# A change to a kernel

A Trainium2 kernel in Tile for eight cores. Each change is traced through the code before it is run; then its result is given, and at the end why.

## The inputs

From the reference program:

~~~python
D_MODEL = 1024
BATCH = 1
SEQ = 256
DEPTH = 1
N_HEADS_ATTN = 8
HEAD_DIM = 64
ATTN_WIDTH = N_HEADS_ATTN * HEAD_DIM
MOBA_BLOCK = 256
MOBA_TOPK = 3
Q_CHUNK = 32
ROPE_THETA = 500000.0
ROT_DIM = HEAD_DIM // 4
CONV_WIDTH = 512
CONV_K = 3
N_BRANCH = 2
IN_COLS = 3 * ATTN_WIDTH + 3 * CONV_WIDTH + N_BRANCH * D_MODEL
N_GROUPS = 4
EXPERTS_PER_GROUP = 8
N_EXPERTS = N_GROUPS * EXPERTS_PER_GROUP
TOPK_IN_GROUP = 2
D_EXPERT = 512
MOE_BLOCK = 128
N_MOD = 6
EPS = 1e-6
kernel_name = "hybrid_moba_shortconv_hmoe_block"
_drawn_inputs = setup_float32
def setup_float32(seed: int = 0) -> dict:
    key = jax.random.key(0)
    ks = jax.random.split(key, 24)
    L, D = DEPTH, D_MODEL
    f32 = jnp.float32
    nrm = lambda k, shape, s: jax.random.normal(k, shape, f32) * s
    return {
        "x": nrm(ks[0], (BATCH, SEQ, D), 1.0),
        "c": nrm(ks[1], (BATCH, D), 1.0),
        "w_ada": nrm(ks[2], (L, D, N_MOD * D), 0.5 * D ** -0.5),
        "b_ada": nrm(ks[3], (L, N_MOD * D), 0.02),
        "g_norm1": 1.0 + nrm(ks[4], (L, D), 0.02),
        "g_norm2": 1.0 + nrm(ks[5], (L, D), 0.02),
        "w_in": nrm(ks[6], (L, D, IN_COLS), D ** -0.5),
        "g_q": 1.0 + nrm(ks[7], (L, HEAD_DIM), 0.02),
        "g_k": 1.0 + nrm(ks[8], (L, HEAD_DIM), 0.02),
        "conv_w": nrm(ks[9], (L, CONV_K, CONV_WIDTH), CONV_K ** -0.5),
        "conv_b": nrm(ks[10], (L, CONV_WIDTH), 0.02),
        "w_pa": nrm(ks[11], (L, ATTN_WIDTH, D), ATTN_WIDTH ** -0.5),
        "w_pb": nrm(ks[12], (L, CONV_WIDTH, D), CONV_WIDTH ** -0.5),
        "w_o": nrm(ks[13], (L, D, D), D ** -0.5),
        "w_rg": nrm(ks[14], (L, D, N_GROUPS), D ** -0.5),
        "b_rg": nrm(ks[15], (L, N_GROUPS), 0.01),
        "w_re": nrm(ks[16], (L, D, N_EXPERTS), D ** -0.5),
        "b_re": nrm(ks[17], (L, N_EXPERTS), 0.01),
        "w1": nrm(ks[18], (L, N_EXPERTS, D, D_EXPERT), D ** -0.5),
        "w3": nrm(ks[19], (L, N_EXPERTS, D, D_EXPERT), D ** -0.5),
        "w2": nrm(ks[20], (L, N_EXPERTS, D_EXPERT, D), D_EXPERT ** -0.5),
    }
def setup_float32(seed=0):
    import zlib
    import numpy as np
    out = dict(_drawn_inputs(seed))
    spreads = {}
    factors = {'g_norm1': 5.427,
     'g_norm2': 27.151,
     'g_q': 64.0,
     'g_k': 64.0,
     'conv_b': 54.474,
     'b_rg': 200.0,
     'b_re': 64.0}
    for name, (base, spread) in spreads.items():
        noise = np.random.default_rng([zlib.crc32(name.encode()), seed]).standard_normal(out[name].shape)
        drawn = base * np.exp(spread * noise) if base else spread * noise
        out[name] = __import__('jax').numpy.asarray(drawn.astype(out[name].dtype))
    for name, factor in factors.items():
        out[name] = (out[name] * factor).astype(out[name].dtype)
    return out
def setup_inputs():
    return {k: jnp.asarray(v).astype(jnp.bfloat16) for k, v in setup_float32(0).items()}
~~~

## The kernel

This version passes the check below. Parts that the changes do not touch are left out, as marked.

~~~python
import numpy as np
import concourse.bass as bass
import concourse.tile as tile
from concourse import mybir
ALL = ("core_a", "core_b", "hbm")
BF = mybir.dt.bfloat16
F16 = mybir.dt.float16
F32 = mybir.dt.float32
AF = mybir.ActivationFunctionType
ALU = mybir.AluOpType
AX = mybir.AxisListType
EPS = 1e-6
CAP = 32
PIECES = ((0, 512), (512, 256), (768, 256))
WIN = 6
ET = mybir.EngineType
ENGINES = (ET.Pool, ET.Activation, ET.PE, ET.DVE, ET.SP)
GROUPS = [list(range(8))]
def input_shard_spec():
    return {
        "w_ada": (None, None, ALL),
        "b_ada": (None, ALL),
# ... lines 23 to 32 left out
    }
def _const_tables():
    p = np.arange(128)
    pos = np.arange(256, dtype=np.float32)
    inv = (np.float32(500000.0) ** (-np.arange(0, 16, 2, dtype=np.float32) / np.float32(16))).astype(np.float32)
    ang = pos[:, None] * inv[None, :]
    cos, sin = np.cos(ang).astype(np.float32), np.sin(ang).astype(np.float32)
    c4 = np.repeat(cos.reshape(2, 128, 1, 8), 2, axis=2).transpose(1, 0, 2, 3).reshape(128, 32)
    s4 = np.repeat(sin.reshape(2, 128, 1, 8), 2, axis=2).transpose(1, 0, 2, 3).reshape(128, 32)
    jcol = (p % 32 + 1).astype(np.float32)[:, None]
    iota = np.broadcast_to(np.arange(1, 33, dtype=np.float32)[None], (128, 32))
    return np.ascontiguousarray(np.concatenate([c4, s4, jcol, iota], axis=1).astype(np.float32))
def kernel(tc, ins, outs):
# ... lines 46 to 50 left out
    with (tc.sbuf_pool(name="sb", bufs=1) as sb, tc.psum_pool(name="ps", bufs=4) as ps,
          tc.psum_pool(name="ph", bufs=4) as ph):
        def T(shape, dt, name):
            return sb.tile(shape, dt, name=name)
        early = tc.sbuf_pool(name="early", bufs=1)
        early_p = early.__enter__()
        def TE(shape, dt, name):
            return early_p.tile(shape, dt, name=name)
        def P(shape, dt, name):
            return ps.tile(shape, dt, name=name, tag="bank")
        def PH(shape, dt, name):
            return ph.tile(shape, dt, name=name, tag="hold")
        class Ordered:
            def __init__(self, engine):
                self.engine = engine
            def __getattr__(self, name):
                f = getattr(self.engine, name)
                def call(*args, **kwargs):
                    i = f(*args, **kwargs)
                    self.last = tc.keep_in_program_order(i)
                    return i
                return call
        sp = Ordered(nc.sync)
        dma = sp.dma_start
        vec = Ordered(nc.vector)
        act = Ordered(nc.scalar)
        pool = nc.gpsimd
        pe = Ordered(nc.tensor)
        mm = pe.matmul
        tr = pe.transpose
        def after(i, j):
            tc.add_manual_dep(i.ins, j.ins.name,
                              mybir.DependencyInfo(mybir.DependencyClass.Sync, mybir.DependencyReason.DATA),
                              reason="order of loads")
        def pow2(m):
            vec.tensor_scalar(m, m, 1e-30, None, op0=ALU.max)
            vec.tensor_scalar(m.bitcast(mybir.dt.int32), m.bitcast(mybir.dt.int32), 0x7F800000, None, op0=ALU.bitwise_and)
        act.preload_act_table_set("natural_log_exp_and_others")
        rows = T([14, 128], BF, "rows")
        rowsg = T([16, 128], BF, "rowsg")
        xt = TE([128, 2, 1024], BF, "xt")
        wada = TE([128, 8, 768], BF, "wada")
        wada_v = ins["w_ada"][0].rearrange("(k p) c -> p k c", p=128)
        win = TE([128, 8, 640], BF, "win")
        win_v = ins["w_in"][0].rearrange("(k p) c -> p k c", p=128)
        grow = T([1, 128], BF, "grow")
        crow = T([4, 128], BF, "crow")
        con = T([128, table.shape[1]], F32, "con")
        wro = T([128, 36], BF, "wro")
        wr = T([128, 8, 36], BF, "wr")
        def load_win64(j):
            return dma(out=win[:, :, 64 * j:64 * j + 64], in_=win_v[:, :, bass.ds(pid * 64 + 512 * j, 64)])
        def load_wada(i):
            return dma(out=wada[:, 2 * i:2 * i + 2, :], in_=wada_v[:, 2 * i:2 * i + 2, :])
        dma(out=xt[:, 0, :], in_=ins["x"][0, 0:128, :])
# ... lines 106 to 121 left out
        dma(out=crow[3:4, 64:128], in_=ins["conv_b"][0:1, :])
        identf = T([128, 128], F32, "identf")
        identb = T([128, 128], BF, "identb")
        identh = T([128, 128], F16, "identh")
        idown = T([128, 16], BF, "idown")
        pool.memset(identf[:], 0.0)
        pool.affine_select(out=identf[:], in_=identf[:], compare_op=ALU.not_equal, fill=1.0, base=0,
                           pattern=[[-1, 128]], channel_multiplier=1)
        vec.tensor_copy(identb[:], identf[:])
        vec.tensor_copy(identh[:], identf[:])
        vec.tensor_copy(idown[:], identf[:, bass.ds(pid * 16, 16)])
        trib = T([128, 128], BF, "trib")
        pool.memset(trib[:], 0.0)
        pool.affine_select(out=trib[:], in_=trib[:], compare_op=ALU.is_ge, fill=-1e30, base=0,
                           pattern=[[-1, 128]], channel_multiplier=1)
        UO = T([128, 256], BF, "UO")
        pool.memset(UO[:], 1.0)
        pool.affine_select(out=UO[:, 0:128], in_=UO[:, 0:128], compare_op=ALU.is_ge, fill=0.0, base=0,
                           pattern=[[1, 128]], channel_multiplier=-1)
        onesb = T([128, 128], BF, "onesb")
        pool.memset(onesb[:], 1.0)
        onesf = T([128, 32], F32, "onesf")
        pool.memset(onesf[:], 1.0)
        epsc = T([128, 1], F32, "epsc")
        pool.memset(epsc[:], EPS)
        X = T([32, 32, 32], BF, "X")
        pool.tensor_copy(X[:], identf[0:32, 0:32].unsqueeze(2).to_broadcast([32, 32, 32]))
        u = T([128, 258], F32, "u")
        pool.memset(u[64:128, 0:2], 0.0)
        Wc = T([128, 8, 256], BF, "Wc")
        mod_s = T([128, 6], F32, "mod_s")
        mod = T([128, 8, 6], F32, "mod")
        yas = T([16, 4, 256], BF, "yas")
        yb2 = T([128, 256], F16, "yb2")
        ybs = T([16, 1032], F16, "ybs")
        YAB = T([128, 2, 1032], F16, "YAB")
        YA = YAB[:, 0, 0:1024].bitcast(BF)
        YB = YAB[:, 1]
        PP = T([128, 4, 8, 130], F16, "PP")
        part = [PP[:, i] for i in range(2)]
        PR = [PP[:, 2 + i] for i in range(2)]
        FR = [T([128, 8, 128], F32, "FR%d" % i) for i in range(2)]
        h2t = T([32, 1024], BF, "h2t")
        x1t = T([32, 1024], BF, "x1t")
        cw = T([32, 36], F32, "cw")
        H2 = T([128, 2, 1024], BF, "H2")
        CW = T([128, 2, 36], F32, "CW")
        X1S = T([128, 2, 128], BF, "X1S")
        NP = range(len(PIECES))
        ys = [T([128, w], BF, "ys%d" % n) for n, (_, w) in enumerate(PIECES)]
        YR = [T([128, 8, w // 8], BF, "YR%d" % n) for n, (_, w) in enumerate(PIECES)]
        os_ = [T([128, 2, w // 8], BF, "os%d" % n) for n, (_, w) in enumerate(PIECES)]
        OA = [T([128, 2, 8, w // 8], BF, "OA%d" % n) for n, (_, w) in enumerate(PIECES)]
        L = slice(0, 64)
        H = slice(64, 128)
        with tc.collective(replica_groups=GROUPS,
                           shared_outs=[t[:] for t in (mod, wr, H2, CW, X1S, *FR, *YR, *OA)] + [YA, YB, *PR],
                           sems=16) as cc:
            s_mod, s_w, s_b, s_a, s_p0, s_p1, s_h, s_c, s_x, s_y0, s_y1, s_y2, s_o0, s_o1, s_o2, s_f = cc.sems
            bc = cc.remote_dma_broadcast_einops
            colp = P([128, 14], BF, "colp")
            tr(colp[:], rows[:], identb[0:14, 0:14])
            cols = T([128, 30], F32, "cols")
            vec.tensor_copy(cols[:, 0:14], colp[:])
            th = T([128, 8], F32, "th")
            act.activation(th[:], cols[:, 0:8], AF.Exp, scale=-1.0)
            vec.tensor_scalar(th[:], th[:], 1.0, None, op0=ALU.add)
            vec.reciprocal(th[:], th[:])
            sc = T([128, 8], F16, "sc")
            vec.tensor_mul(sc[:], cols[:, 0:8], th[:])
            ss = T([128, 2], F32, "ss")
            rst = T([128, 2], F32, "rst")
            xn = TE([128, 2, 1024], F16, "xn")
            tp = [PH([128, 4, 256], F16, "tp%d" % g) for g in range(2)]
            for t in range(2):
                act.activation(Wc[:, 0:4, :].rearrange("p a b -> p (a b)"), xt[:, t, :], AF.Square, accum_out=ss[:, t:t + 1])
                act.activation(rst[:, t:t + 1], ss[:, t:t + 1], AF.Ln, scale=1.0 / 1024, bias=epsc[:])
                act.activation(rst[:, t:t + 1], rst[:, t:t + 1], AF.Exp, scale=-0.5)
                vec.tensor_scalar(xn[:, t, :], xt[:, t, :], rst[:, t:t + 1], None, op0=ALU.mult)
            modp = P([128, 6], F32, "modp")
            def modp_mm(k):
                for i in range(6):
                    m = mm(modp[:, i:i + 1], lhsT=wada[:, k, 128 * i:128 * i + 128], rhs=sc[:, k:k + 1],
                           start=(k == 0 and i == 0), stop=(k == 7), skip_group_check=True)
                return m
            def x_tr(t):
                for k in range(8):
                    tr(tp[k // 4][:, k % 4, 128 * t:128 * t + 128], xn[:, t, 128 * k:128 * k + 128], identh[:])
            modp_mm(0)
            modp_mm(1)
# ... lines 212 to 219 left out
            vec.tensor_add(mod_s[:], modp[:], cols[:, 8:14])
            i1 = bc(mod[:], mod_s[:], remote_sem=s_mod, repeat="R p f -> S p R f")
            iw = bc(wr[:], wro[:], remote_sem=s_w, repeat="R p f -> S p R f")
            after(dma(out=con[:], in_=con_d[:]), gate)
            for j in (5, 4):
                load_win64(j)
            for j in (1, 0):
                dma(out=win[:, :, 384 + 128 * j:512 + 128 * j],
                    in_=win_v[:, :, bass.ds(pid * 128 + 3072 + 1024 * j, 128)])
            wpab = T([128, 2, 4, 128], BF, "wpab")
            dma(out=wpab[:, 1], in_=ins["w_pb"][0].rearrange("(q a) c -> q a c", a=4))
            brow = T([1, 36], BF, "brow")
            dma(out=brow[:, 0:4], in_=ins["b_rg"][0:1, :])
            dma(out=brow[:, 4:36], in_=ins["b_re"][0:1, :])
            dma(out=wpab[:, 0], in_=ins["w_pa"][0].rearrange("(q a) c -> q a c", a=4))
            wo = T([128, 8, 128], BF, "wo")
            last = [dma(out=wo[:], in_=ins["w_o"][0].rearrange("p (k c) -> p k c", c=128))]
            def wload(out_, in_):
                i = dma(out=out_, in_=in_)
                if len(last) >= WIN:
                    after(i, last[-WIN])
                last.append(i)
            W1 = T([128, 4, 8, 512], BF, "W1")
            W3 = T([128, 4, 8, 512], BF, "W3")
            for (W, nm) in ((W1, "w1"), (W3, "w3")):
                for e in range(4):
                    v = ins[nm][0, e].rearrange("(k p) f -> p k f", p=128)
                    for i in range(8):
                        wload(W[:, e, i], v[:, i])
            c4 = con[:, 0:32]
# ... lines 250 to 253 left out
            for k in range(8):
                for h in range(2):
                    mm(xoT_p[:, k, 16 * h:16 * h + 16], lhsT=xt[:, h, 128 * k:128 * k + 128],
                       rhs=idown[:], start=(k == 0 and h == 0), stop=True, skip_group_check=True)
            xoT = T([128, 8, 32], F32, "xoT")
            act.copy(xoT[:], xoT_p[:])
            colg = P([128, 16], BF, "colg")
            tr(colg[:], rowsg[:], identb[0:16, 0:16])
            vec.tensor_copy(cols[:, 14:30], colg[:])
            grp = P([128, 128], F32, "grp")
            mm(grp[:], lhsT=onesb[0:1, :], rhs=grow[:], start=True, stop=True)
            grb = T([128, 2, 64], F32, "grb")
            act.copy(grb[:], grp[:].rearrange("p (a d) -> p a d", a=2))
            cc.wait_inc(s_mod, i1, acquire=[mod[:]])
            modf = mod[:].rearrange("p r f -> p (r f)")
            A1 = T([128, 8], F32, "A1")
            vec.scalar_tensor_tensor(A1[:], modf[:, 8:16], 1.0, cols[:, 14:22], op0=ALU.add, op1=ALU.mult)
            hT = TE([128, 8, 256], F16, "hT")
            KO = (0, 4, 1, 5, 2, 6, 3, 7)
            for k in KO:
                if k >= 4:
                    act.activation(hT[:, k, :], tp[k // 4][:, k % 4, :], AF.Identity, scale=A1[:, k:k + 1], bias=modf[:, k:k + 1])
                else:
                    vec.tensor_scalar(hT[:, k, :], tp[k // 4][:, k % 4, :], A1[:, k:k + 1], modf[:, k:k + 1],
                                      op0=ALU.mult, op1=ALU.add)
            A2 = T([128, 8], F32, "A2")
            vec.scalar_tensor_tensor(A2[:], modf[:, 32:40], 1.0, cols[:, 22:30], op0=ALU.add, op1=ALU.mult)
# ... lines 281 to 287 left out
            for k in range(8):
                for (a_, j) in ((0, 0), (1, 2)):
                    mm(cvx[H, a_, :], lhsT=win[:, k, 192 + 64 * j:256 + 64 * j], rhs=hT[:, k, :],
                       start=(k == 0 and a_ == 0), stop=(k == 7), skip_group_check=True)
            qk_ps = qkvp[:, :, 0:128].rearrange("p t (a d) -> p t a d", a=2)
            sq = T([128, 2, 2, 64], F32, "sq")
            act.activation(sq[:], qk_ps, AF.Square)
            qg = T([128, 2, 2, 64], F32, "qg")
            vec.tensor_mul(qg[:], qk_ps, grb[:].unsqueeze(1).to_broadcast([128, 2, 2, 64]))
            qss = T([128, 4], F32, "qss")
            vec.tensor_reduce(qss[:], sq[:].rearrange("p t a d -> p (t a) d"), axis=AX.X, op=ALU.add)
            rq = T([128, 2, 2], F32, "rq")
            rqf = rq[:].rearrange("p t a -> p (t a)")
# ... lines 301 to 304 left out
            rb = T([128, 4, 2, 8], F32, "rb")
            c4v = c4.rearrange("p (f d) -> p f d", f=4).unsqueeze(2).to_broadcast([128, 4, 2, 8])
            s4v = s4.rearrange("p (f d) -> p f d", f=4).unsqueeze(2).to_broadcast([128, 4, 2, 8])
            vec.tensor_mul(ra[:], q16, c4v)
            vec.tensor_mul(rb[:], q16, s4v)
            vec.tensor_sub(q16[:, :, 0, :], ra[:, :, 0, :], rb[:, :, 1, :])
            vec.tensor_add(q16[:, :, 1, :], ra[:, :, 1, :], rb[:, :, 0, :])
            kr = T([128, 2, 64], F32, "kr")
            vec.tensor_mul(kr[:], qg[:, :, 1, :], rq[:, :, 1:2].to_broadcast([128, 2, 64]))
            rq8 = T([128, 2], F32, "rq8")
            vec.tensor_scalar(rq8[:], rq[:, :, 0], 0.125, None, op0=ALU.mult)
            xbs = T([128, 256], F32, "xbs")
            act.copy(xbs[H], cvx[H, 0, :])
            ccp = P([128, 4], BF, "ccp")
            tr(ccp[H, :], crow[:, 64:128], identb[0:4, 0:4])
            cc4 = T([128, 4], F32, "cc4")
            vec.tensor_copy(cc4[H], ccp[H])
            qT_p = P([64, 256], F32, "qT_p")
            kT_p = P([64, 256], F32, "kT_p")
            for t in range(2):
                tr(qT_p[:, 128 * t:128 * t + 128], qg[:, t, 0, :], identf[:])
            for t in range(2):
                tr(kT_p[:, 128 * t:128 * t + 128], kr[:, t, :], identf[:])
            qT = T([64, 256], F32, "qT")
            kT = T([64, 256], F32, "kT")
            act.copy(qT[:], qT_p[:])
            vec.tensor_copy(kT[:], kT_p[:])
            scp = P([128, 3, 128], F32, "scp")
            mm(scp[:, 0, :], lhsT=identb[:], rhs=trib[:], start=True, stop=False, skip_group_check=True)
            mm(scp[:, 2, :], lhsT=identb[:], rhs=trib[:], start=False, stop=False, skip_group_check=True)
            mm(scp[:, 0, :], lhsT=qT[:, 0:128], rhs=kT[:, 0:128], start=False, stop=True, skip_group_check=True)
            mm(scp[:, 1:3, :], lhsT=qT[:, 128:256], rhs=kT[:], start=False, stop=True, skip_group_check=True)
            y0 = T([128, 256], F32, "y0")
            yb = T([128, 256], F32, "yb")
            vec.tensor_mul(u[H, 2:258], cvx[H, 1, :], xbs[H])
            vec.tensor_scalar(y0[H], u[H, 2:258], cc4[H, 2:3], cc4[H, 3:4], op0=ALU.mult, op1=ALU.add)
            vec.scalar_tensor_tensor(y0[H], u[H, 1:257], cc4[H, 1:2], y0[H], op0=ALU.mult, op1=ALU.add)
            vec.scalar_tensor_tensor(y0[H], u[H, 0:256], cc4[H, 0:1], y0[H], op0=ALU.mult, op1=ALU.add)
            for k in range(8):
                mm(cvb[H], lhsT=win[:, k, 256:320], rhs=hT[:, k, :], start=(k == 0), stop=(k == 7))
            gtp = PH([128, 2, 256], F32, "gtp")
            for j in (1, 0):
                for k in range(8):
                    mm(gtp[:, j, :], lhsT=win[:, k, 384 + 128 * j:512 + 128 * j], rhs=hT[:, k, :],
                       start=(k == 0 and j == 1), stop=(k == 7), skip_group_check=True)
            early.__exit__(None, None, None)
            late = tc.sbuf_pool(name="late", bufs=1, reuse_waits="tile")
            late_p = late.__enter__()
            W2 = late_p.tile([128, 4, 4, 1024], BF, name="W2")
            for (c0, cw_) in PIECES:
                for f2 in range(2):
                    for e in range(4):
                        v = ins["w2"][0, e].rearrange("(k p) f -> p k f", p=128)
                        for i in range(cw_ // 256):
                            wd = 2 // (cw_ // 256)
                            wload(W2[:, e, 2 * f2 + wd * i:2 * f2 + wd * i + wd, c0:c0 + cw_], v[:, 2 * f2 + wd * i:2 * f2 + wd * i + wd, c0:c0 + cw_])
            vsb = T([128, 2, 64], BF, "vsb")
            act.copy(vsb[:], qkvp[:, :, 128:192])
            nmx = T([128, 2], F32, "nmx")
            vec.tensor_reduce(nmx[:, 0:1], scp[:, 0, :], axis=AX.X, op=ALU.max, negate=True)
            vec.tensor_reduce(nmx[:, 1:2], scp[:, 1:3, :].rearrange("p a k -> p (a k)"), axis=AX.X, op=ALU.max, negate=True)
            vec.tensor_mul(nmx[:], nmx[:], rq8[:])
            pex = T([128, 3, 128], F32, "pex")
            den = T([128, 2], F32, "den")
            pn = T([128, 3, 128], BF, "pn")
            act.activation(pex[:, 0, :], scp[:, 0, :], AF.Exp, scale=rq8[:, 0:1], bias=nmx[:, 0:1], accum_out=den[:, 0:1])
            act.activation(pex[:, 1:3, :], scp[:, 1:3, :], AF.Exp, scale=rq8[:, 1:2], bias=nmx[:, 1:2], accum_out=den[:, 1:2])
            vec.tensor_mul(yb[H], y0[H], cvb[H])
            ysc = T([128, 2], F32, "ysc")
            vec.tensor_reduce(ysc[H, 0:1], yb[H], axis=AX.X, op=ALU.max, apply_absolute_value=True)
            pow2(ysc[H, 0:1])
            vec.reciprocal(ysc[H, 1:2], ysc[H, 0:1])
            vec.tensor_scalar(yb2[H], yb[H], ysc[H, 1:2], None, op0=ALU.mult)
            ysp = P([16, 4], F32, "ysp")
            for a in range(4):
                mm(ysp[:, a:a + 1], lhsT=identf[H, 64 + a:128:4], rhs=ysc[H, 0:1], start=True, stop=True)
            ybp = [P([16, 2, 256], F32, "ybp%d" % i) for i in range(2)]
            for a in range(4):
                mm(ybp[a // 2][:, a % 2, :], lhsT=identh[H, 64 + a:128:4], rhs=yb2[H], start=True, stop=True)
            act.copy(ybs[:, 1024:1032].bitcast(F32), ysp[:])
            for i in range(2):
                act.copy(ybs[:, 512 * i:512 * i + 512], ybp[i][:].rearrange("p a t -> p (a t)"))
            ib = bc(YB, ybs[:], remote_sem=s_b, repeat="R p f -> S (R p) f")
            vec.reciprocal(den[:], den[:])
            vec.tensor_scalar(pn[:, 0, :], pex[:, 0, :], den[:, 0:1], None, op0=ALU.mult)
            vec.tensor_scalar(pn[:, 1:3, :], pex[:, 1:3, :], den[:, 1:2], None, op0=ALU.mult)
            pT_p = P([128, 3, 128], BF, "pT_p")
            for b in range(3):
                tr(pT_p[:, b, :], pn[:, b, :], identb[:])
            pT = T([128, 3, 128], BF, "pT")
            vec.tensor_copy(pT[:], pT_p[:])
            for i in range(2):
                yap = P([16, 2, 256], F32, "yap")
                for a in (2 * i, 2 * i + 1):
                    v0, v1 = (vsb[:, t, a:64:4] for t in range(2))
                    mm(yap[:, a % 2, 0:128], lhsT=v0, rhs=pT[:, 0, :], start=True, stop=True)
                    mm(yap[:, a % 2, 128:256], lhsT=v0, rhs=pT[:, 1, :], start=True, stop=False)
                    mm(yap[:, a % 2, 128:256], lhsT=v1, rhs=pT[:, 2, :], start=False, stop=True)
                (act.copy if i == 0 else vec.tensor_copy)(yas[:, 2 * i:2 * i + 2, :], yap[:])
            ia = bc(YA, yas[:].rearrange("p a t -> p (a t)"), remote_sem=s_a, repeat="R p f -> S (R p) f")
            gt = T([128, 2, 256], F32, "gt")
            for j in (1, 0):
# ... lines 407 to 411 left out
            vec.tensor_copy(wrf[:], wr[:])
            browf = T([1, 36], F32, "browf")
            vec.tensor_copy(browf[:], brow[:])
            shb = T([128, 8, 32], F32, "shb")
            vec.tensor_copy(shb[:], modf[:, 24:32].unsqueeze(2).to_broadcast([128, 8, 32]))
            lbp = P([32, 36], F32, "lbp")
            for k in range(8):
                mm(lbp[:], lhsT=shb[:, k, :], rhs=wrf[:, k, :], start=(k == 0), stop=False)
            mm(lbp[:], lhsT=onesf[0:1, :], rhs=browf[:], start=False, stop=True)
            lb = T([32, 36], F32, "lb")
            act.copy(lb[:], lbp[:])
            cc.wait_inc(s_b, ib, acquire=[YB])
            wpbs = T([128, 4, 128], BF, "wpbs")
            vec.tensor_mul(wpbs[:], wpab[:, 1], YB[:, 1024:1032].bitcast(F32).unsqueeze(2).to_broadcast([128, 4, 128]))
            pb = P([128, 256], F32, "pb")
            for a in range(4):
                mm(pb[:], lhsT=wpbs[:, a, :], rhs=YB[:, 256 * a:256 * a + 256], start=(a == 0), stop=(a == 3))
            mb = T([128, 256], F32, "mb")
            mbh = T([128, 256], BF, "mbh")
            mbl = T([128, 256], BF, "mbl")
            ma = T([128, 256], BF, "ma")
            vec.tensor_mul(mb[:], gt[:, 1, :], pb[:])
            vec.tensor_copy(mbh[:], mb[:])
            vec.tensor_sub(mbl[:], mb[:], mbh[:])
            cc.wait_inc(s_a, ia, acquire=[YA])
            pa = P([128, 256], F32, "pa")
            for a in range(4):
                mm(pa[:], lhsT=wpab[:, 0, a, :], rhs=YA[:, 256 * a:256 * a + 256], start=(a == 0), stop=(a == 3))
            vec.tensor_mul(ma[:], gt[:, 0, :], pa[:])
            ip = []
            ga1 = modf[:, 16:24]
            gs = T([128, 8], F32, "gs")
            for g in range(2):
                pps = []
                for k in range(4 * g, 4 * g + 4):
                    if k % 2 == 0:
                        pp = PH([128, 2, 256], F32, "pp")
                        pps.append(pp)
                    for (i, m_) in enumerate((mbh, mbl)):
                        mm(pp[:, k % 2, :], lhsT=wo[:, k, :], rhs=m_[:], start=(k % 2 == 0 and i == 0), stop=False,
                           skip_group_check=True)
                    if k % 2 == 1:
                        for k_ in (k - 1, k):
                            mm(pp[:, k_ % 2, :], lhsT=wo[:, k_, :], rhs=ma[:], start=False, stop=True, skip_group_check=True)
                K = slice(4 * g, 4 * g + 4)
                pm = T([128, 4], F32, "pm%d" % g)
                psc = T([128, 2], F32, "psc%d" % g)
                for i in range(2):
                    vec.tensor_reduce(pm[:, 2 * i:2 * i + 2], pps[i][:], axis=AX.X, op=ALU.max, apply_absolute_value=True)
                vec.tensor_mul(pm[:], pm[:], ga1[:, K])
                vec.tensor_reduce(psc[:, 0:1], pm[:], axis=AX.X, op=ALU.max, apply_absolute_value=True)
                pow2(psc[:, 0:1])
                vec.reciprocal(psc[:, 1:2], psc[:, 0:1])
                vec.tensor_scalar(gs[:, K], ga1[:, K], psc[:, 1:2], None, op0=ALU.mult)
                pool.tensor_copy(part[g][:, :, 128:130].bitcast(F32), psc[:, 0:1].unsqueeze(2).to_broadcast([128, 8, 1]))
                for k4 in range(4):
                    k = 4 * g + k4
                    dst_ = part[g][:, :, 32 * k4:32 * k4 + 32].rearrange("p s (h i) -> p s h i", h=2)
                    src_ = pps[k4 // 2][:, k4 % 2, :].rearrange("p (h s i) -> p s h i", h=2, s=8)
                    if k4 < 2:
                        act.activation(dst_, src_, AF.Copy, scale=gs[:, k:k + 1])
                    else:
                        vec.tensor_scalar(dst_, src_, gs[:, k:k + 1], None, op0=ALU.mult)
                ip.append(bc(PR[g], part[g], remote_sem=(s_p0, s_p1)[g], rearrange="R p S f -> S p R f"))
            wra = T([128, 8, 36], F32, "wra")
            vec.tensor_mul(wra[:], wrf[:], A2[:].unsqueeze(2).to_broadcast([128, 8, 36]))
            g2T_p = P([8, 128], F32, "g2T_p")
            tr(g2T_p[:], modf[:, 40:48], identf[:])
            g2T = T([8, 128], F32, "g2T")
            act.copy(g2T[:], g2T_p[:])
            g2r = T([128, 1024], F32, "g2r")
            for g in range(2):
                g2p = P([128, 512], F32, "g2p")
                for k4 in range(4):
                    mm(g2p[:, 128 * k4:128 * k4 + 128], lhsT=identf[0:8, 4 * g + k4:4 * g + k4 + 1].to_broadcast([8, 128]), rhs=g2T[:], start=True, stop=True)
                act.copy(g2r[:, 512 * g:512 * g + 512], g2p[:])
            x1 = T([128, 8, 32], F32, "x1")
            ub = T([128, 8, 32], BF, "ub")
            sq2 = T([128, 8, 32], F32, "sq2")
            s2p = P([32, 1], F32, "s2p")
            lgp = P([32, 36], F32, "lgp")
            h2p = PH([32, 1024], BF, "h2p")
            x1p = PH([32, 1024], BF, "x1p")
            x1b = T([128, 8, 32], BF, "x1b")
            for g in range(2):
                cc.wait_inc((s_p0, s_p1)[g], ip[g], acquire=[PR[g]])
                K = slice(4 * g, 4 * g + 4)
                xk = x1[:, K].rearrange("p k t -> p (k t)")
                for r in range(8):
                    vec.scalar_tensor_tensor(xk, PR[g][:, r, 0:128], PR[g][:, r, 128:130].bitcast(F32),
                                             xk if r else xoT[:, K].rearrange("p k t -> p (k t)"), op0=ALU.mult, op1=ALU.add)
                act.activation(sq2[:, K], x1[:, K], AF.Square)
                vec.tensor_mul(ub[:, K], x1[:, K], A2[:, K].unsqueeze(2).to_broadcast([128, 4, 32]))
                for k in range(4 * g, 4 * g + 4):
                    mm(lgp[:], lhsT=x1[:, k, :], rhs=wra[:, k, :], start=(k == 0), stop=(k == 7))
                for k in range(4 * g, 4 * g + 4):
                    mm(s2p[:], lhsT=sq2[:, k, :], rhs=onesf[:, 0:1], start=(k == 0), stop=(k == 7))
                for k in range(4 * g, 4 * g + 4):
                    tr(h2p[:, 128 * k:128 * k + 128], ub[:, k, :], identb[:])
            rs2 = cw[:, 35:36]
            act.activation(rs2, s2p[:], AF.Ln, scale=1.0 / 1024, bias=epsc[0:32, :])
            act.activation(rs2, rs2, AF.Exp, scale=-0.5)
            lg = T([32, 36], F32, "lg")
            vec.scalar_tensor_tensor(lg[:], lgp[:], rs2, lb[:], op0=ALU.mult, op1=ALU.add)
            act.copy(h2t[:], h2p[:])
            ngm = T([32, 1], F32, "ngm")
            gm = T([32, 1], F32, "gm")
            vec.tensor_reduce(gm[:], lg[:, 0:4], axis=AX.X, op=ALU.max)
            vec.tensor_scalar(ngm[:], gm[:], -1.0, None, op0=ALU.mult)
            gmask = T([32, 4], F32, "gmask")
            vec.tensor_scalar(gmask[:], lg[:, 0:4], gm[:], -1e30, op0=ALU.is_lt, op1=ALU.mult)
            gex = T([32, 4], F32, "gex")
            act.activation(gex[:], lg[:, 0:4], AF.Exp, bias=ngm[:], accum_out=cw[:, 34:35])
            vec.tensor_add(cw[:, 0:32].rearrange("p (g e) -> p g e", g=4), lg[:, 4:36].rearrange("p (g e) -> p g e", g=4),
                           gmask[:].unsqueeze(2).to_broadcast([32, 4, 8]))
            top = T([32, 8], F32, "top")
            vec.max(out=top[:], in_=cw[:, 0:32])
            vec.tensor_copy(cw[:, 32:34], top[:, 0:2])
            ih = ic = ix = 0
            hq = [slice(16 * h, 16 * h + 16) for h in range(2)]
            for h in range(2):
                ic += bc(CW[:, h, :], cw[hq[h], :], remote_sem=s_c, repeat="R p f -> S (R p) f")
            for h in range(2):
                ih += bc(H2[:, h, :], h2t[hq[h], :], remote_sem=s_h, repeat="R p f -> S (R p) f")
            act.copy(x1b[:], x1[:])
            for k in range(8):
                tr(x1p[:, 128 * k:128 * k + 128], x1b[:, k, :], identb[:])
            x1v = x1t[:].rearrange("p (s d) -> p s d", s=8)
            act.copy(x1v[:, :, 0:64], x1p[:, 0:512].rearrange("p (s d) -> p s d", s=8))
            act.copy(x1v[:, :, 64:128].rearrange("p s (a d) -> p s a d", a=2),
                     x1p[:, 512:1024].rearrange("p (a s d) -> p s a d", a=2, s=8))
            for h in range(2):
# ... lines 544 to 591 left out
            for i in loads:
                if i.ins.engine in before:
                    tc.add_manual_dep(i.ins, before[i.ins.engine].ins.name,
# ... lines 595 to 629 left out
            sl = late_p.tile([128, 512], F32, name="sl")
# ... lines 631 to 634 left out
            for f2 in range(2):
                F = slice(256 * f2, 256 * f2 + 256)
# ... lines 637 to 647 left out
            s_y, s_o = (s_y0, s_y1, s_y2), (s_o0, s_o1, s_o2)
            def down(n):
                c0, w = PIECES[n]
                yp = PH([128, w], F32, "yp%d" % n)
                for f in range(4):
                    for e in range(4):
                        mm(yp[32 * e:32 * e + 32, :], lhsT=hidT[:, f, 32 * e:32 * e + 32],
                           rhs=W2[:, e, f, c0:c0 + w], start=(f == 0), stop=(f == 3))
                vec.tensor_mul(ys[n][:], yp[:], g2r[:, c0:c0 + w])
                iy[n] = bc(YR[n][:], ys[n][:].rearrange("p (s d) -> p s d", s=8), remote_sem=s_y[n],
                           rearrange="R p S f -> S p R f")
            def combine(n):
                c0, w = PIECES[n]
                cc.wait_inc(s_y[n], iy[n], acquire=[YR[n][:]])
# ... lines 662 to 672 left out
            with tc.If(over > CAP):
# ... lines 674 to 676 left out
                HT = YAB[:].rearrange("p a b -> p (a b)")[:, 0:2048].bitcast(BF).rearrange("p (k t) -> p k t", k=8)
# ... lines 678 to 730 left out
~~~

## The check

Each version is built for the chip and then run in the instruction-level simulator with its race detector on. The run must end, and the outputs must be finite and agree with the reference within bounds. A version can fail by a data race, a semaphore race, a deadlock, NaN or inf, wrong values, a read of memory that it has not written, or a refusal by the build. The simulator fills memory that was never written with NaN and refuses most reads of bytes that still belong to an earlier tile. Tile gives a tile its slot at its first write; tiles of one tag take their slots in the order in which the code first writes them, while other ready work may be reordered; a deadlock over slots is found when the kernel is built.

## Change 1, to the kernel above

~~~diff
--- before.py
+++ after.py
@@ -83,7 +83,6 @@
                               mybir.DependencyInfo(mybir.DependencyClass.Sync, mybir.DependencyReason.DATA),
                               reason="order of loads")
         def pow2(m):
-            vec.tensor_scalar(m, m, 1e-30, None, op0=ALU.max)
             vec.tensor_scalar(m.bitcast(mybir.dt.int32), m.bitcast(mybir.dt.int32), 0x7F800000, None, op0=ALU.bitwise_and)
         act.preload_act_table_set("natural_log_exp_and_others")
         rows = T([14, 128], BF, "rows")
@@ -149,15 +148,17 @@
         u = T([128, 258], F32, "u")
         pool.memset(u[64:128, 0:2], 0.0)
         Wc = T([128, 8, 256], BF, "Wc")
+        st = T([128, 6], F32, "st")
+        pool.memset(st[:], 0.0)
         mod_s = T([128, 6], F32, "mod_s")
         mod = T([128, 8, 6], F32, "mod")
         yas = T([16, 4, 256], BF, "yas")
         yb2 = T([128, 256], F16, "yb2")
-        ybs = T([16, 1032], F16, "ybs")
-        YAB = T([128, 2, 1032], F16, "YAB")
+        ybs = T([16, 1044], F16, "ybs")
+        YAB = T([128, 2, 1044], F16, "YAB")
         YA = YAB[:, 0, 0:1024].bitcast(BF)
         YB = YAB[:, 1]
-        PP = T([128, 4, 8, 130], F16, "PP")
+        PP = T([128, 4, 8, 128], F16, "PP")
         part = [PP[:, i] for i in range(2)]
         PR = [PP[:, 2 + i] for i in range(2)]
         FR = [T([128, 8, 128], F32, "FR%d" % i) for i in range(2)]
@@ -234,6 +235,16 @@
             dma(out=wpab[:, 0], in_=ins["w_pa"][0].rearrange("(q a) c -> q a c", a=4))
             wo = T([128, 8, 128], BF, "wo")
             last = [dma(out=wo[:], in_=ins["w_o"][0].rearrange("p (k c) -> p k c", c=128))]
+            mg = T([128, 4, 32], BF, "mg")
+            mgs = T([128, 2, 512], BF, "mgs")
+            def halve(src, dst, scratch, n):
+                while n > 64:
+                    h_ = n // 2
+                    pool.tensor_tensor(scratch[..., 0:h_], src[..., 0:h_], src[..., h_:n], op=ALU.abs_max)
+                    src, n = scratch, h_
+                pool.tensor_tensor(dst, src[..., 0:32], src[..., 32:64], op=ALU.abs_max)
+            halve(wpab[:].rearrange("p b a c -> p b (a c)"), mg[:, 0:2, :], mgs[:, :, 0:256], 512)
+            halve(wo[:].rearrange("p k c -> p (k c)"), mg[:, 2, :], mgs[:].rearrange("p a b -> p (a b)"), 1024)
             def wload(out_, in_):
                 i = dma(out=out_, in_=in_)
                 if len(last) >= WIN:
@@ -360,6 +371,8 @@
                             wload(W2[:, e, 2 * f2 + wd * i:2 * f2 + wd * i + wd, c0:c0 + cw_], v[:, 2 * f2 + wd * i:2 * f2 + wd * i + wd, c0:c0 + cw_])
             vsb = T([128, 2, 64], BF, "vsb")
             act.copy(vsb[:], qkvp[:, :, 128:192])
+            halve(vsb[:].rearrange("p t d -> p (t d)"), mg[:, 3, :], mgs[:, 0, :], 128)
+            vec.tensor_reduce(st[:, 5:6], modf[:, 16:24], axis=AX.X, op=ALU.max, apply_absolute_value=True)
             nmx = T([128, 2], F32, "nmx")
             vec.tensor_reduce(nmx[:, 0:1], scp[:, 0, :], axis=AX.X, op=ALU.max, negate=True)
             vec.tensor_reduce(nmx[:, 1:2], scp[:, 1:3, :].rearrange("p a k -> p (a k)"), axis=AX.X, op=ALU.max, negate=True)
@@ -371,17 +384,24 @@
             act.activation(pex[:, 1:3, :], scp[:, 1:3, :], AF.Exp, scale=rq8[:, 1:2], bias=nmx[:, 1:2], accum_out=den[:, 1:2])
             vec.tensor_mul(yb[H], y0[H], cvb[H])
             ysc = T([128, 2], F32, "ysc")
-            vec.tensor_reduce(ysc[H, 0:1], yb[H], axis=AX.X, op=ALU.max, apply_absolute_value=True)
+            vec.tensor_reduce(st[H, 4:5], yb[H], axis=AX.X, op=ALU.max, apply_absolute_value=True)
+            vec.tensor_scalar(ysc[H, 0:1], st[H, 4:5], 1e-30, None, op0=ALU.max)
             pow2(ysc[H, 0:1])
             vec.reciprocal(ysc[H, 1:2], ysc[H, 0:1])
             vec.tensor_scalar(yb2[H], yb[H], ysc[H, 1:2], None, op0=ALU.mult)
-            ysp = P([16, 4], F32, "ysp")
+            vec.tensor_reduce(st[:, 0:4], mg[:], axis=AX.X, op=ALU.max)
+            stp = P([6, 128], F32, "stp")
+            tr(stp[:], st[:], identf[:])
+            smx = T([6, 1], F32, "smx")
+            vec.tensor_reduce(smx[:], stp[:], axis=AX.X, op=ALU.max)
+            ysp = P([16, 10], F32, "ysp")
             for a in range(4):
                 mm(ysp[:, a:a + 1], lhsT=identf[H, 64 + a:128:4], rhs=ysc[H, 0:1], start=True, stop=True)
             ybp = [P([16, 2, 256], F32, "ybp%d" % i) for i in range(2)]
             for a in range(4):
                 mm(ybp[a // 2][:, a % 2, :], lhsT=identh[H, 64 + a:128:4], rhs=yb2[H], start=True, stop=True)
-            act.copy(ybs[:, 1024:1032].bitcast(F32), ysp[:])
+            mm(ysp[:, 4:10], lhsT=smx[:].to_broadcast([6, 16]), rhs=identf[0:6, 0:6], start=True, stop=True)
+            act.copy(ybs[:, 1024:1044].bitcast(F32), ysp[:])
             for i in range(2):
                 act.copy(ybs[:, 512 * i:512 * i + 512], ybp[i][:].rearrange("p a t -> p (a t)"))
             ib = bc(YB, ybs[:], remote_sem=s_b, repeat="R p f -> S (R p) f")
@@ -421,8 +441,27 @@
             lb = T([32, 36], F32, "lb")
             act.copy(lb[:], lbp[:])
             cc.wait_inc(s_b, ib, acquire=[YB])
+            gst = YB[:, 1024:1044].bitcast(F32)
+            gsp = P([6, 128], F32, "gsp")
+            tr(gsp[:], gst[:, 4:10], identf[:])
+            gmx = T([6, 1], F32, "gmx")
+            vec.tensor_reduce(gmx[:], gsp[:], axis=AX.X, op=ALU.max)
+            gmp = P([128, 6], F32, "gmp")
+            mm(gmp[:], lhsT=gmx[:].to_broadcast([6, 128]), rhs=identf[0:6, 0:6], start=True, stop=True)
             wpbs = T([128, 4, 128], BF, "wpbs")
-            vec.tensor_mul(wpbs[:], wpab[:, 1], YB[:, 1024:1032].bitcast(F32).unsqueeze(2).to_broadcast([128, 4, 128]))
+            vec.tensor_mul(wpbs[:], wpab[:, 1], gst[:, 0:4].unsqueeze(2).to_broadcast([128, 4, 128]))
+            gmb = T([128, 6], F32, "gmb")
+            vec.tensor_copy(gmb[:], gmp[:])
+            bnd = T([128, 4], F32, "bnd")
+            vec.tensor_mul(bnd[:, 0:2], gmb[:, 0:2], gmb[:, 3:5])
+            vec.tensor_tensor(bnd[:, 2:3], bnd[:, 0:1], bnd[:, 1:2], op=ALU.add)
+            vec.tensor_scalar(bnd[:, 2:3], bnd[:, 2:3], gmb[:, 2:3], gmb[:, 5:6], op0=ALU.mult, op1=ALU.mult)
+            vec.tensor_scalar(bnd[:, 2:3], bnd[:, 2:3], 128.0 * 512.0, 1e-30, op0=ALU.mult, op1=ALU.max)
+            pow2(bnd[:, 2:3])
+            vec.reciprocal(bnd[:, 3:4], bnd[:, 2:3])
+            gs = T([128, 8], F32, "gs")
+            vec.tensor_scalar(gs[:], modf[:, 16:24], bnd[:, 3:4], 16384.0, op0=ALU.mult, op1=ALU.mult)
+            vec.tensor_scalar(bnd[:, 2:3], bnd[:, 2:3], 1.0 / 16384, None, op0=ALU.mult)
             pb = P([128, 256], F32, "pb")
             for a in range(4):
                 mm(pb[:], lhsT=wpbs[:, a, :], rhs=YB[:, 256 * a:256 * a + 256], start=(a == 0), stop=(a == 3))
@@ -439,40 +478,25 @@
                 mm(pa[:], lhsT=wpab[:, 0, a, :], rhs=YA[:, 256 * a:256 * a + 256], start=(a == 0), stop=(a == 3))
             vec.tensor_mul(ma[:], gt[:, 0, :], pa[:])
             ip = []
-            ga1 = modf[:, 16:24]
-            gs = T([128, 8], F32, "gs")
-            for g in range(2):
-                pps = []
-                for k in range(4 * g, 4 * g + 4):
-                    if k % 2 == 0:
-                        pp = PH([128, 2, 256], F32, "pp")
-                        pps.append(pp)
+            for g in range(4):
+                pp = PH([128, 2, 256], F32, "pp")
+                for k2 in range(2):
                     for (i, m_) in enumerate((mbh, mbl)):
-                        mm(pp[:, k % 2, :], lhsT=wo[:, k, :], rhs=m_[:], start=(k % 2 == 0 and i == 0), stop=False,
+                        mm(pp[:, k2, :], lhsT=wo[:, 2 * g + k2, :], rhs=m_[:], start=(k2 == 0 and i == 0), stop=False,
                            skip_group_check=True)
-                    if k % 2 == 1:
-                        for k_ in (k - 1, k):
-                            mm(pp[:, k_ % 2, :], lhsT=wo[:, k_, :], rhs=ma[:], start=False, stop=True, skip_group_check=True)
-                K = slice(4 * g, 4 * g + 4)
-                pm = T([128, 4], F32, "pm%d" % g)
-                psc = T([128, 2], F32, "psc%d" % g)
-                for i in range(2):
-                    vec.tensor_reduce(pm[:, 2 * i:2 * i + 2], pps[i][:], axis=AX.X, op=ALU.max, apply_absolute_value=True)
-                vec.tensor_mul(pm[:], pm[:], ga1[:, K])
-                vec.tensor_reduce(psc[:, 0:1], pm[:], axis=AX.X, op=ALU.max, apply_absolute_value=True)
-                pow2(psc[:, 0:1])
-                vec.reciprocal(psc[:, 1:2], psc[:, 0:1])
-                vec.tensor_scalar(gs[:, K], ga1[:, K], psc[:, 1:2], None, op0=ALU.mult)
-                pool.tensor_copy(part[g][:, :, 128:130].bitcast(F32), psc[:, 0:1].unsqueeze(2).to_broadcast([128, 8, 1]))
-                for k4 in range(4):
-                    k = 4 * g + k4
-                    dst_ = part[g][:, :, 32 * k4:32 * k4 + 32].rearrange("p s (h i) -> p s h i", h=2)
-                    src_ = pps[k4 // 2][:, k4 % 2, :].rearrange("p (h s i) -> p s h i", h=2, s=8)
-                    if k4 < 2:
+                for k2 in range(2):
+                    mm(pp[:, k2, :], lhsT=wo[:, 2 * g + k2, :], rhs=ma[:], start=False, stop=True, skip_group_check=True)
+                for k2 in range(2):
+                    k = 2 * g + k2
+                    k4 = k % 4
+                    dst_ = part[k // 4][:, :, 32 * k4:32 * k4 + 32].rearrange("p s (h i) -> p s h i", h=2)
+                    src_ = pp[:, k2, :].rearrange("p (h s i) -> p s h i", h=2, s=8)
+                    if g % 2 == 1:
                         act.activation(dst_, src_, AF.Copy, scale=gs[:, k:k + 1])
                     else:
                         vec.tensor_scalar(dst_, src_, gs[:, k:k + 1], None, op0=ALU.mult)
-                ip.append(bc(PR[g], part[g], remote_sem=(s_p0, s_p1)[g], rearrange="R p S f -> S p R f"))
+                if g % 2 == 1:
+                    ip.append(bc(PR[g // 2], part[g // 2], remote_sem=(s_p0, s_p1)[g // 2], rearrange="R p S f -> S p R f"))
             wra = T([128, 8, 36], F32, "wra")
             vec.tensor_mul(wra[:], wrf[:], A2[:].unsqueeze(2).to_broadcast([128, 8, 36]))
             g2T_p = P([8, 128], F32, "g2T_p")
@@ -496,10 +520,14 @@
             for g in range(2):
                 cc.wait_inc((s_p0, s_p1)[g], ip[g], acquire=[PR[g]])
                 K = slice(4 * g, 4 * g + 4)
-                xk = x1[:, K].rearrange("p k t -> p (k t)")
-                for r in range(8):
-                    vec.scalar_tensor_tensor(xk, PR[g][:, r, 0:128], PR[g][:, r, 128:130].bitcast(F32),
-                                             xk if r else xoT[:, K].rearrange("p k t -> p (k t)"), op0=ALU.mult, op1=ALU.add)
+                r4 = T([128, 4, 128], F32, "r4_%d" % g)
+                vec.tensor_add(r4[:], PR[g][:, 0:4], PR[g][:, 4:8])
+                r2 = T([128, 2, 128], F32, "r2_%d" % g)
+                vec.tensor_add(r2[:], r4[:, 0:2], r4[:, 2:4])
+                r1 = T([128, 128], F32, "r1_%d" % g)
+                vec.tensor_add(r1[:], r2[:, 0], r2[:, 1])
+                vec.scalar_tensor_tensor(x1[:, K].rearrange("p k t -> p (k t)"), r1[:], bnd[:, 2:3],
+                                         xoT[:, K].rearrange("p k t -> p (k t)"), op0=ALU.mult, op1=ALU.add)
                 act.activation(sq2[:, K], x1[:, K], AF.Square)
                 vec.tensor_mul(ub[:, K], x1[:, K], A2[:, K].unsqueeze(2).to_broadcast([128, 4, 32]))
                 for k in range(4 * g, 4 * g + 4):
~~~

### Trace

1. The hunks, in order:
 - `pow2` loses its 1e-30 floor.
 - New SBUF `st` [128,6], zeroed by Pool. `ybs` and `YAB` rows go 1032 to 1044, and `PP` rows 130 to 128.
 - New `mg`, `mgs` and `halve` on Pool, reading `wpab` and `wo`.
 - A third `halve` reads `vsb`. A reduction of `modf` fills `st[:, 5:6]`.
 - The conv maximum goes to `st[H, 4:5]`. New tag-"bank" tile `stp`; `ysp` widens to 10 columns; new `smx`.
 - After the wait on `s_b`: `gst`, `gsp`, `gmx`, `gmp`, `gmb`, `bnd`, and an earlier `gs`.
 - The `pp` loop becomes four trips; `ga1`, `pm`, `psc` go.
 - The sum over eight ranks becomes a tree `r4`, `r2`, `r1`.

2. Does any printed `pow2` caller lose its floor? `ysc[H, 0:1]` is made by `vec.tensor_scalar(ysc[H, 0:1], st[H, 4:5], 1e-30, None, op0=ALU.max)`. `bnd[:, 2:3]` ends with `op0=ALU.mult, op1=ALU.max` and 1e-30. The third caller, `psc`, is removed. Callers in the omitted lines cannot be seen.

3. Layout of the new rows. `ybs[:, 1024:1044].bitcast(F32)` is 20 halves, so 10 words, equal to `ysp` [16,10]. `YB` starts 1044 × 2 = 2088 bytes into `YAB`, a multiple of 4, and its words begin 2048 bytes on, so the float32 view is aligned. `YB` is [128,1044] and the source [16,1044] over 8 ranks fills 128 partitions. `YA` still has 1024 halves. `HT` takes 2048 of now 2088 halves. `PP` uses outside the printed lines are unseen.

4. `halve`, by hand. First call, n = 512: scratch 0:256 gets abs_max of source 0:256 and 256:512. Then n = 256: 0:128 from 0:128 and 128:256 of scratch, output on exactly the first input's addresses. Then n = 128 to 64, the loop stops, and `dst` [128,2,32] gets 0:32 against 32:64. Second call: n = 1024 needs 512 scratch elements; flattened `mgs` has 1024. Third: n = 128 needs 64 of 512. All of `mg[:, 0:4]` is thus written: 0 is w_pa, 1 is w_pb, 2 is `wo`, 3 is v. The operands are SBUF and no PSUM is touched, as Pool requires. Each lane stays on its own partition, so the Trainium skill's warning that the Pool cores are not ordered against each other (GPSIMD Engine Reference) is not met. The skill does not list `abs_max` for Pool; whether the builder takes it, and the ellipsis slices, rests on unprinted code.

5. Is every byte of `st` written before `tr(stp[:], st[:], identf[:])`? Columns 0:4 come from the `mg` reduction, column 5 on all partitions from `modf[:, 16:24]`, column 4 on `H` from `yb`. Column 4 on partitions 0 to 63 holds zero from `pool.memset(st[:], 0.0)`, harmless under a maximum of absolute values. Tile orders the Pool memset before the vector writes.

6. Shapes of the maxima. `stp` is [6,128]; `smx` [6,1] is its row maximum. `mm(ysp[:, 4:10], lhsT=smx[:].to_broadcast([6, 16]), rhs=identf[0:6, 0:6]...)` gives out[m,n] = smx[n]. This matmul uses start=True in a bank whose columns 0 to 3 are already finished. By the PSUM page the start clears written-bits and not data; columns 0:4 receive no further accumulation, so they survive to `act.copy`. After the broadcast, `gsp` transposes `gst[:, 4:10]`, and `gmp` repeats the trick for 128 partitions. All cores hold the same six numbers.

7. Tag "bank" has four slots. New order near here: scp, stp, ysp, ybp0, ybp1, pT_p. Can `stp` starve? Its only reader, the `smx` reduce, precedes `ysp` in program order, and the vector engine reaches it without needing `ysp`. Its inputs `mg` need Pool, which needs `wpab`, `wo` and `vsb`; `vsb` is an act copy printed earlier. `scp` is released by the `nmx` reductions and two Exp, both earlier. `ysp` stays open over ybp0 and ybp1: three slots at most, and its last matmul needs only `smx`. So pT_p finds stp's or scp's slot. Next come yap, yap, lbp, gsp, gmp, pb: `gsp` is read by `gmx` before `gmp` is written, and `gmp` by `gmb` before `pb`. Whether qkvp and cvb share this tag is in omitted lines, but their printed readers (`vsb`, `yb`) come before the new tiles need slots.

8. Loads: could Pool waiting on `wo` form a circle? `wo` is issued before the W1 stream and depends on nothing Pool computes here. W2 waits for the early tiles, none of which `halve` reads. No edge runs back.

9. Is the bound a true bound? pa sums 512 terms, each at most max|w_pa| × max|v|, since attention weights sum to about one. pb is at most 512 × max|w_pb| × max|y|. The gates in the omitted lines appear to be at most one, which cannot be confirmed. pp sums 128 terms of `wo`. `bnd` columns: `gmb[:, 0:2]` × `gmb[:, 3:5]` pairs w_pa with v and w_pb with y; then `gmb[:, 2:3]` (wo), `gmb[:, 5:6]` (gate), and 128 × 512. `pow2` truncates by less than 2, so |part| < 2 × 16384 = 32768, below the float16 maximum of 65504. Rounding slack of a few percent does not reach it.

10. The other end: does so loose a bound flush values in float16? Take y up to some thousands: bound near 128 × 0.14 × 512 × 0.2 × 6000 × 2, about 2e7; pp near 35. Scaled: about 0.03, some 500 times above the smallest normal, 6e-5. Subnormal steps of 6e-8 are then about 2e-6 relative. Smaller y tightens the bound. Power-of-two scales keep the relative rounding of the old format, so routing should not move.

11. The undo: `gs` carries 16384/bound, computed before `bnd[:, 2:3]` is multiplied by 1/16384, and vector program order keeps the reciprocal ahead too. The final `scalar_tensor_tensor` multiplies by bound/16384. Both scales agree on every core because step 6's numbers do.

12. New `pp` loop. g = 0: k 0,1 into part[0] columns 0:64 on vector. g = 1: k 2,3 into 64:128 on act, then the first broadcast. g = 3: k 6,7, `part[1]`, second broadcast. All of `part` is written before each send. Within one `pp` bank: start at k2 = 0, i = 0; k2 = 1 finds cleared bits and overwrites; `ma` accumulates after. Each `pp` has a single reading engine. Four "hold" tiles follow `gtp`, as many as earlier, each released by its own evacuation. `len(ip)` is 2, matching `ip[g]`.

13. Tree: `PR[g][:, 0:4]` plus `[:, 4:8]` into float32 [128,4,128], then 2, then 1: eight ranks, each once. r1 [128,128] matches the flattened views of `x1` and `xoT`. Inputs all start at partition 0. Waits on s_p0 and s_p1 still stand before the reads.

14. Removed names `ga1`, `pps`, `psc` have no printed user left. SBUF grows by about 9.5 KiB; the total cannot be formed from the printed parts, so a refusal for space stays a small risk.

15. No printed line yields a fault. The riskiest new access is the read of `gst[:, 4:10]` out of broadcast memory; `cc.wait_inc(s_b, ib, acquire=[YB])` closes it, with `ysp[:, 4:10]` copied into `ybs` before the send. Remaining doubts are space and the Pool `abs_max`. The forecast is that this version will pass.

Verdict before the run: it passes the check (chance of passing: 80 in 100).

### Result

The version was refused by the build.

~~~text
AssertionError: tensor_tensor on nc.gpsimd: abs_max with in0 dt.bfloat16, in1 dt.bfloat16 and out dt.bfloat16 has no Pool-engine datapath: with a floating-point out the Pool engine runs only pow, or add, subtract and mult on floating-point inputs (neuron-cc: NCC_IBIR766 "the Pool engine only supports pow/add/subtract/mult for float TensorTensor", or NCC_IXCG966 / NCC_IXCG083 when in0 is a 32- or 64-bit integer); use nc.vector.tensor_tensor
~~~

## Trying a fix

The build refuses a `tensor_tensor` on `nc.gpsimd` whose op is `abs_max` and whose in0, in1 and out are bfloat16. For a floating-point out it allows Pool only pow, add, subtract and mult. `pool` is `nc.gpsimd`; both lines of `halve`, added by the change, use that op, and `wpab`, `wo`, `vsb`, `mg` and `mgs` are all bfloat16. The first call already meets the refusal, and the other two calls would meet it too. A repair can supply the same per-partition absolute maxima in `st[:, 0:4]` from an engine that can form them. `vec.tensor_reduce` with `apply_absolute_value=True` does it in one step, as for `st[:, 5:6]`. Placing the reductions where `mg` was reduced keeps the in-order `vec` from waiting early for `wo`. `halve`, `mg` and `mgs` then have no use.

~~~diff
--- before.py
+++ after.py
@@ -236,14 +236,4 @@
             wo = T([128, 8, 128], BF, "wo")
             last = [dma(out=wo[:], in_=ins["w_o"][0].rearrange("p (k c) -> p k c", c=128))]
-            mg = T([128, 4, 32], BF, "mg")
-            mgs = T([128, 2, 512], BF, "mgs")
-            def halve(src, dst, scratch, n):
-                while n > 64:
-                    h_ = n // 2
-                    pool.tensor_tensor(scratch[..., 0:h_], src[..., 0:h_], src[..., h_:n], op=ALU.abs_max)
-                    src, n = scratch, h_
-                pool.tensor_tensor(dst, src[..., 0:32], src[..., 32:64], op=ALU.abs_max)
-            halve(wpab[:].rearrange("p b a c -> p b (a c)"), mg[:, 0:2, :], mgs[:, :, 0:256], 512)
-            halve(wo[:].rearrange("p k c -> p (k c)"), mg[:, 2, :], mgs[:].rearrange("p a b -> p (a b)"), 1024)
             def wload(out_, in_):
                 i = dma(out=out_, in_=in_)
@@ -372,5 +362,4 @@
             vsb = T([128, 2, 64], BF, "vsb")
             act.copy(vsb[:], qkvp[:, :, 128:192])
-            halve(vsb[:].rearrange("p t d -> p (t d)"), mg[:, 3, :], mgs[:, 0, :], 128)
             vec.tensor_reduce(st[:, 5:6], modf[:, 16:24], axis=AX.X, op=ALU.max, apply_absolute_value=True)
             nmx = T([128, 2], F32, "nmx")
@@ -390,5 +379,7 @@
             vec.reciprocal(ysc[H, 1:2], ysc[H, 0:1])
             vec.tensor_scalar(yb2[H], yb[H], ysc[H, 1:2], None, op0=ALU.mult)
-            vec.tensor_reduce(st[:, 0:4], mg[:], axis=AX.X, op=ALU.max)
+            vec.tensor_reduce(st[:, 0:2], wpab[:].rearrange("p b a c -> p b (a c)"), axis=AX.X, op=ALU.max, apply_absolute_value=True)
+            vec.tensor_reduce(st[:, 2:3], wo[:].rearrange("p k c -> p (k c)"), axis=AX.X, op=ALU.max, apply_absolute_value=True)
+            vec.tensor_reduce(st[:, 3:4], vsb[:].rearrange("p t d -> p (t d)"), axis=AX.X, op=ALU.max, apply_absolute_value=True)
             stp = P([6, 128], F32, "stp")
             tr(stp[:], st[:], identf[:])
~~~

No Pool `abs_max` remains, and columns 0 to 3 of `st` are again written before `tr(stp[:], st[:], identf[:])`, with the same maxima. The patch adds no tile and frees 2304 bytes per partition. A fault hidden behind the refusal is the main risk: `ysp` takes matmuls with operands from partitions 64 to 127 and then one from partitions 0 to 5 in one bank, and the space total and left-out lines are unseen. A pass is still more likely than not. Chance of passing: 74 in 100.

The patched version passed the check.

The run confirms that the refusal is gone and that the three vector reductions give `st[:, 0:4]` usable values; the patched version was not run on a chip. The patch cures the fault. It gives up the change's use of Pool for these maxima, so `vec` carries that work.

## Why change 1 failed

The deciding rule comes from the message: with a floating-point output, Pool's `tensor_tensor` runs only pow, or add, subtract and mult on floating-point inputs. The Trainium skill's GPSIMD Engine Reference advises the Vector engine for elementwise work. Before the change no printed line met the rule: the absolute maxima were formed by `vec.tensor_reduce` with `apply_absolute_value=True`, and the maxima of `wpab`, `wo` and `vsb` were not taken.

On a chip. The build refuses this version, so no program exists and nothing reaches a chip.

The trace in hindsight. Step 4 met the fault and left it open. It counted the halvings and checked memory and partitions, then wrote that whether the builder takes `abs_max` on Pool "rests on unprinted code". Step 15 kept the doubt, yet its "No printed line yields a fault" was false, and the forecast still was a pass. The refused operation is printed, though the rule that refuses it is not. Operand legality was treated as settled by SBUF placement, and the opcode was left as a residue.

The printed kernel gave a hint, though no proof: its visible Pool calls are `memset`, `affine_select` and `tensor_copy`, while absolute maxima go through `vec.tensor_reduce`. `abs_max` was the only new arithmetic opcode on Pool and deserved the most weight.

Step 14's "about 9.5 KiB" is slightly high: `mg`, `mgs` and the six tree tiles are 9472 bytes, and `PP` gives back 128, with only small tiles besides. Step 15 called the `gst` read the riskiest access; the Pool opcode was riskier, and the patched version passed with that read unchanged.

To carry over. When a change puts a `tensor_tensor` on Pool, check the opcode together with the operand dtypes: by this message a floating-point output allows only pow, or add, subtract and mult on floating-point inputs, and `abs_max` is refused.
